# A change to a kernel

A Trainium2 kernel in Tile. Each change is traced through the code before it is run; then its result is given, and at the end why.

## The inputs

From the reference program:

~~~python
D_MODEL = 1024
BATCH = 1
SEQ = 512
DEPTH = 2
GRID_W = 64
HEAD_DIM = 64
Q_BLOCK = 128
ROPE_THETA = 10000.0
EPS = 1e-6
A_HEADS = 8
A_KV_HEADS = 2
B_HEADS = 8
B_Q_RANK = 384
B_KV_RANK = 256
B_NOPE = 64
B_ROPE = 32
B_V = 64
C_HEADS = 16
C_WIN_ROWS = 8
C_WIN_COLS = 16
D_FF = 4 * D_MODEL
A_Q = A_HEADS * HEAD_DIM
A_KV = A_KV_HEADS * HEAD_DIM
EVEN_SPLITS = (A_Q, A_Q + A_KV, A_Q + 2 * A_KV, A_Q + 2 * A_KV + B_Q_RANK,
               A_Q + 2 * A_KV + B_Q_RANK + B_KV_RANK)
EVEN_IN = A_Q + 2 * A_KV + B_Q_RANK + B_KV_RANK + B_ROPE
MIX_WIDTH = A_HEADS * HEAD_DIM + B_HEADS * B_V
C_WIDTH = C_HEADS * HEAD_DIM
N_EVEN = (DEPTH + 1) // 2
N_ODD = DEPTH // 2
kernel_name = "hybrid_gqa_mla_natten_encoder"
_drawn_inputs = setup_inputs
def setup_inputs(seed: int = 0) -> dict:
    key = jax.random.key(seed)
    ks = jax.random.split(key, 20)
    def w(k, shape, fan_in):
        return jax.random.normal(k, shape, jnp.float32) * (fan_in ** -0.5)
    def gain(k, shape):
        return 1.0 + 0.05 * jax.random.normal(k, shape, jnp.float32)
    return {
        "x": jax.random.normal(ks[0], (BATCH, SEQ, D_MODEL), jnp.float32),
        "norm_mix": gain(ks[1], (DEPTH, D_MODEL)),
        "ev_w_in": w(ks[2], (N_EVEN, D_MODEL, EVEN_IN), D_MODEL),
        "ev_a_q_norm": gain(ks[3], (N_EVEN, HEAD_DIM)),
        "ev_a_k_norm": gain(ks[4], (N_EVEN, HEAD_DIM)),
        "ev_b_q_norm": gain(ks[5], (N_EVEN, B_Q_RANK)),
        "ev_b_w_uq": w(ks[6], (N_EVEN, B_Q_RANK, B_HEADS * (B_NOPE + B_ROPE)), B_Q_RANK),
        "ev_b_kv_norm": gain(ks[7], (N_EVEN, B_KV_RANK)),
        "ev_b_w_ukv": w(ks[8], (N_EVEN, B_KV_RANK, B_HEADS * (B_NOPE + B_V)), B_KV_RANK),
        "ev_w_out": w(ks[9], (N_EVEN, MIX_WIDTH, D_MODEL), MIX_WIDTH),
        "od_w_qkv": w(ks[10], (N_ODD, D_MODEL, 3 * C_WIDTH), D_MODEL),
        "od_rpb": 0.1 * jax.random.normal(ks[11], (N_ODD, C_HEADS, 2 * C_WIN_ROWS - 1, 2 * C_WIN_COLS - 1), jnp.float32),
        "od_w_out": w(ks[12], (N_ODD, C_WIDTH, D_MODEL), C_WIDTH),
        "norm_ffn": gain(ks[13], (DEPTH, D_MODEL)),
        "ffn_w_up": w(ks[14], (DEPTH, D_MODEL, D_FF), D_MODEL),
        "ffn_w_down": w(ks[15], (DEPTH, D_FF, D_MODEL), D_FF),
        "final_norm": gain(ks[16], (D_MODEL,)),
    }
def setup_inputs(seed=0):
    import zlib
    import numpy as np
    out = dict(_drawn_inputs(seed))
    spreads = {}
    factors = {'norm_mix': 3.628,
     'ev_a_q_norm': 8.0,
     'ev_a_k_norm': 8.0,
     'ev_b_q_norm': 8.0,
     'ev_b_kv_norm': 8.0,
     'od_rpb': 7.032}
    for name, (base, spread) in spreads.items():
        noise = np.random.default_rng([zlib.crc32(name.encode()), seed]).standard_normal(out[name].shape)
        drawn = base * np.exp(spread * noise) if base else spread * noise
        out[name] = __import__('jax').numpy.asarray(drawn.astype(out[name].dtype))
    for name, factor in factors.items():
        out[name] = (out[name] * factor).astype(out[name].dtype)
    return out
~~~

## The kernel

This version passes the check below. Parts that the changes do not touch are left out, as marked.

~~~python
import math
from contextlib import ExitStack
import concourse.bass as bass
import concourse.tile as tile
from concourse import mybir
from concourse._compat import with_exitstack
F32 = mybir.dt.float32
F32R = mybir.dt.float32r
I32 = mybir.dt.int32
AF = mybir.ActivationFunctionType
ALU = mybir.AluOpType
AX = mybir.AxisListType
PSUM = bass.MemoryType.PSUM
S = 512
D = 1024
P = 128
KD = D // P
FF = 4 * D
EPS = 1e-6
NEG = -1e30
NSLOT = 30
ROWS = 8
COLS = 64
C_ID, C_I1, C_I2, C_ROPE = 0, 128, 178, 182
N_CST = C_ROPE + 4 * S
def f32(ap):
    return ap.bitcast(F32)
@with_exitstack
def encoder_kernel(ctx: ExitStack, tc: tile.TileContext, ins, out, dbg=None):
    nc = tc.nc
    PE, ACT, DVE, POOL, SP = nc.tensor, nc.scalar, nc.vector, nc.gpsimd, nc.sync
    big = ctx.enter_context(tc.tile_pool(name="big", bufs=1))
    wp = ctx.enter_context(tc.tile_pool(name="wp", bufs=3))
    scp = ctx.enter_context(tc.tile_pool(name="scp", bufs=6))
    pp = ctx.enter_context(tc.tile_pool(name="pp", bufs=5))
    tp = ctx.enter_context(tc.tile_pool(name="tp", bufs=6))
    ps = ctx.enter_context(tc.tile_pool(name="ps", bufs=1, space=PSUM))
    dr = ctx.enter_context(tc.tile_pool(name="dr", bufs=1, space=bass.MemoryType.DRAM))
    free = list(range(NSLOT))
    def take(n=1):
        assert len(free) >= n, "out of slots"
        got = [free.pop(0) for _ in range(n)]
        return got
    def give(*slots):
        free.extend(slots)
    cnt = [0]
    def nm(s):
        cnt[0] += 1
        return f"{s}_{cnt[0]}"
    class Slot:
        def __init__(self, dt=F32R):
            self.i = take()[0]
            self.t = big.tile([P, 1024], dt, tag=f"a{self.i}", name=nm("a"))
        def pair(self):
            return self.t.rearrange("p (a b) -> p a b", a=2)
        def free(self):
            give(self.i)
    def bank(tag, bufs):
        return ps.tile([P, 512], F32, tag=tag, bufs=bufs, name=nm(tag))
    def mmb():
        return bank("mm", 3)
    def sbk():
        return bank("s", 2)
    def stb():
        return bank("t", 2)
    def ob():
        return bank("o", 1)
    def scratch(dt=F32):
        return scp.tile([P, 512], dt, tag="sc", name=nm("sc"))
    def tiny(n, dt=F32):
        return tp.tile([P, n], dt, tag=f"ti{n}", name=nm("ti"))
    def keep(shape, dt, name):
        return big.tile(shape, dt, tag=name, name=name)
# ... lines 74 to 86 left out
    w_in = ins["ev_w_in"][0]
    def load_x(q, z=None):
        a, m = (0, 256) if z is None else (128 * z, 128)
        SP.dma_start(xq[q].t.rearrange("p (j d) -> p j d", j=4)[:, :, a : a + m],
                     xv[:, :, 256 * q + a : 256 * q + a + m])
# ... lines 92 to 98 left out
    POOL.dma_start(gs.t[48:56, 0:P], ins["final_norm"].rearrange("(k p) -> k p", p=P))
    def idle_work(n, b=None):
        b = b or ob()
        for _ in range(n):
            PE.matmul(b[:, 0:P], ones, ones, start=True, stop=True)
# ... lines 104 to 109 left out
    def gmix(l, k):
        return gT[:, 8 * l + k : 8 * l + k + 1]
    def gffn(l, k):
        return gT[:, 16 + 8 * l + k : 17 + 8 * l + k]
    def gfin(k):
        return gT[:, 32 + k : 33 + k]
    def rsqrt_steps(v, n, then):
        y = tiny(n)
        yi = y.bitcast(I32)
        DVE.tensor_scalar(yi, v.bitcast(I32), 1, None, op0=ALU.logical_shift_right)
        DVE.tensor_scalar(yi, yi, -1, 0x5F3759DF, op0=ALU.mult, op1=ALU.add)
        hv = tiny(n)
        DVE.tensor_scalar(hv, v, -0.5, 1.0, op0=ALU.mult, op1=ALU.mult)
        def newton(y, left):
            a = tiny(n)
            DVE.tensor_tensor(a, y, y, op=ALU.mult)
            DVE.tensor_tensor(a, a, hv, op=ALU.mult)
            y2 = tiny(n)
            DVE.scalar_tensor_tensor(y2, a, 1.5, y, op0=ALU.add, op1=ALU.mult)
            if left:
                soon(lambda: newton(y2, left - 1))
            else:
                then(y2)
        newton(y, 2)
    def rsqrt(v, n):
        got = []
        rsqrt_steps(v, n, got.append)
        return got[0]
    def chunk(parts, nk, ncol, heads=None, eng=None, first=False):
        raw = wp.tile([P, 1024], F32, tag="raw", bufs=4, name=nm("raw"))
        r3 = raw[:, 0 : nk * ncol].rearrange("p (k n) -> p k n", k=nk)
        for lo, n, src in parts:
            dst = r3[:, :, lo : lo + n]
            if len(src.shape) == 3:
                SP.dma_start(dst, src)
            else:
                for k in range(nk):
                    SP.dma_start(dst[:, k].rearrange("p (z m) -> p z m", z=src.shape[2]), src[:, k])
        hi = wp.tile([P, 1024], F32R, tag="whi", name=nm("whi"))
        lo_ = wp.tile([P, 1024], F32R, tag="wlo", name=nm("wlo"))
# ... lines 150 to 152 left out
        def low(to, src, high):
            z = lambda: (eng or DVE).tensor_tensor(to, src, f32(high), op=ALU.subtract)
            if eng:
                z()
            else:
                lows.append(z)
        if heads is None:
            if first:
                DVE.tensor_copy(hi[:, 0:m], raw[:, 0:m])
# ... lines 162 to 173 left out
        return v(hi), v(lo_), lows
    def rows(w, k0, nk):
        return w[k0 * P : (k0 + nk) * P, :].rearrange("(k p) n -> p k n", p=P)
    asked, ready, low_parts = [], [], []
    AHEAD = 2
    def plan(*spec, make=None):
        asked.append((make or chunk, spec))
        return len(asked) - 1
    def weights(i, ahead=AHEAD):
        while len(ready) < min(i + ahead + 1, len(asked)):
            make, spec = asked[len(ready)]
            hi, lo, lows = make(*spec)
            ready.append((hi, lo))
            low_parts.append(lows)
            give_low(len(ready) - fixed[0])
        give_low(i + 1)
        return ready[i]
    fixed = [0]
    given = [0]
    def give_low(n):
        while given[0] < n:
            for z in low_parts[given[0]]:
                z()
            given[0] += 1
    off_d, off_a = [], []
    def soon(z, later=None):
        if fixed[0]:
            (off_d if later is None else later).append(z)
        else:
            z()
    def soon_a(z):
        soon(z, off_a)
    def take_up(later, n=99):
        todo = later[:n]
        del later[:n]
        for z in todo:
            z()
    def catch_up():
        take_up(off_d)
        take_up(off_a)
    def finish_off():
        while off_d or off_a:
            catch_up()
    SEVEN = [(0, 0), (2, 2), (4, 5), (3, 3), (5, 4), (6, 1), (1, 6)]
    def seven_chunk(w, k0, c0):
        raw = wp.tile([P, 1024], F32, tag="raw", bufs=4, name=nm("raw"))
        SP.dma_start(raw[:, 0:512].rearrange("p (k n) -> p k n", k=2), rows(w, k0, 2)[:, :, c0 : c0 + 256])
        r = raw.rearrange("p (b n) -> p b n", n=P)
        POOL.tensor_tensor(r[:, 6], r[:, 0], r[:, 1], op=ALU.subtract)
        POOL.tensor_tensor(r[:, 4:6], r[:, 2:3].to_broadcast([P, 2, P]), r[:, 0:7:6], op=ALU.add)
        POOL.tensor_tensor(r[:, 7], r[:, 3], r[:, 5], op=ALU.subtract)
        hi = wp.tile([P, 1024], F32R, tag="whi", name=nm("whi"))
        lo = wp.tile([P, 1024], F32R, tag="wlo", name=nm("wlo"))
        ACT.activation(hi[:, 0:896], raw[:, 128:1024], AF.Copy)
        return hi, lo, [lambda: DVE.tensor_tensor(lo[:, 0:896], raw[:, 128:1024], f32(hi[:, 0:896]),
                                                  op=ALU.subtract)]
    class Seven:
        def __init__(self, nk):
            self.slots = {}
            self.raw = {}
            self.np = nk // 2
        def number(self, kp, b):
            return 3 * kp + b if b < 3 else 3 * self.np + 4 * kp + b - 3
        def at(self, kp, b):
            q = self.number(kp, b)
            return self.slots[q // 2].t.rearrange("p (q z n) -> p q z n", q=2, z=2)[:, q % 2]
        def sums(self, kp, raw):
            t = Slot(F32)
            self.raw[kp] = raw, t
            r, t_ = (s_.t.rearrange("p (b n) -> p b n", n=256) for s_ in (raw, t))
            POOL.tensor_tensor(t_[:, 0:2], r[:, 0:1].to_broadcast([P, 2, 256]), r[:, 1:3], op=ALU.subtract)
            POOL.tensor_tensor(t_[:, 2], r[:, 2], t_[:, 0], op=ALU.subtract)
            POOL.tensor_tensor(t_[:, 3], r[:, 3], t_[:, 2], op=ALU.subtract)
        def split(self, kp):
            for b in range(7):
                i = self.number(kp, b) // 2
                if i not in self.slots:
                    self.slots[i] = Slot()
            raw, t = self.raw.pop(kp)
            r, t_ = (s_.t.rearrange("p (b n) -> p b n", n=256) for s_ in (raw, t))
            b = 0
            while b < 7:
                q = self.number(kp, b)
                n = 2 if b in (3, 5) or (b < 2 and q % 2 == 0) else 1
                s_ = r[:, 1 + b : 1 + b + n] if b < 3 else t_[:, b - 3 : b - 3 + n]
                if n == 1:
                    d = self.at(kp, b)
                    hi, lo, s_ = d[:, 0], d[:, 1], s_[:, 0]
                else:
                    q = self.number(kp, b)
                    d = self.slots[q // 2].t.rearrange("p (q z n) -> p q z n", q=2, z=2)
                    hi, lo = d[:, :, 0], d[:, :, 1]
                ACT.activation(hi, s_, AF.Copy)
                DVE.tensor_tensor(lo, s_, f32(hi), op=ALU.subtract)
                b += n
            raw.free()
            t.free()
        def free(self):
            for s_ in self.slots.values():
                s_.free()
        def plan(self, w, c0, k0=0):
            return [plan(w, k0 + 2 * kp, c0, make=seven_chunk) for kp in range(self.np)]
        def run(self, ids, evac):
            bk = group(4)
            half = lambda b, z: b[:, 256 * z : 256 * z + 256]
            dst = [(0, 0), (1, 1), (1, 0), (2, 1), (2, 0), (3, 1), (3, 0)]
            for kp in range(self.np):
                hi, lo = weights(ids[kp])
                for n, ((a, b), (i, z)) in enumerate(zip(SEVEN, dst)):
                    x = self.at(kp, b)
                    wh, wl = (y[:, P * a : P * a + P] for y in (hi, lo))
                    o = half(bk[i], z)
                    PE.matmul(o, wh, x[:, 0], start=kp == 0 and n in (0, 1, 3, 5), stop=False, skip_group_check=True)
                    PE.matmul(o, wh, x[:, 1], start=False, stop=False, skip_group_check=True)
                    PE.matmul(o, wl, x[:, 0], start=False, stop=kp == self.np - 1, skip_group_check=True)
                    yield 0.355
            w_ = Slot(F32)
            r = w_.t.rearrange("p (b n) -> p b n", n=256)
            two = lambda b: b.rearrange("p (b n) -> p b n", n=256)
            ACT.activation(r[:, 1], half(bk[0], 0), AF.Copy)
            DVE.tensor_tensor(r[:, 0:4:3], r[:, 1:2].to_broadcast([P, 2, 256]), two(bk[1]), op=ALU.add)
            DVE.tensor_tensor(r[:, 1:3], r[:, 0:1].to_broadcast([P, 2, 256]), two(bk[2]), op=ALU.add)
            DVE.tensor_tensor(r[:, 0], r[:, 1], half(bk[2], 1), op=ALU.add)
            DVE.tensor_tensor(r[:, 1:3], r[:, 1:3], two(bk[3]), op=ALU.add)
            if not evac(w_):
                w_.free()
    flip = [0]
    def group(n):
        flip[0] ^= 1
        if flip[0]:
            return [sbk(), stb(), stb(), ob()][:n]
        return [mmb(), mmb(), mmb(), sbk()][:n]
    MM3 = 0.69
    def product(w, k0, xk, cols, evac, banks=None, kstep=2, stride=None, eng=None, order=None):
        nk = len(xk)
        runs = []
# ... lines 310 to 315 left out
        offs = [sum(m for _, m in cols[:j]) for j in range(len(cols))]
        ids = []
        for kk in range(0, nk, kstep):
            n = min(kstep, nk - kk)
            if len(runs) > 1 and stride:
                src = w[(k0 + kk) * P : (k0 + kk + n) * P, :].rearrange("(k p) (z m) -> p k z m", p=P, m=stride)
                parts = [(0, ncols, src[:, :, 0 : len(runs), runs[0][1] : runs[0][1] + runs[0][2]])]
            else:
                src = rows(w, k0 + kk, n)
                parts = [(o, m, src[:, :, c : c + m]) for o, c, m in runs]
            ids.append(plan(parts, n, ncols, None, eng))
        def run():
            bk = (banks or group)(len(cols))
            def one(kk, k, j):
                hi, lo = weights(ids[kk // kstep])
                x, o, m = xk[kk + k], offs[j], cols[j][1]
                mm3(bk[j][0:m, :], hi[:, k, o : o + m], lo[:, k, o : o + m], x[:, 0, :], x[:, 1, :],
                    kk + k == 0, kk + k == nk - 1)
            for kk in range(0, nk, kstep):
                n = min(kstep, nk - kk)
                last = kk + kstep >= nk
                for a in range(len(cols) if last else n):
                    for b in range(n if last else len(cols)):
                        one(kk, *((b, order[a] if order else a) if last else (a, b)))
                        yield MM3
                    if last:
                        j = order[a] if order else a
                        evac(j, bk[j][0 : cols[j][1], :])
        return run()
    def three(n):
        return [mmb() for _ in range(n)]
    def tiles(c0, n):
        return [(c0 + o, min(P, n - o)) for o in range(0, n, P)]
    def dense(w, xk, col0, ncols, evac, k0=0):
        for _ in product(w, k0, xk, tiles(col0, ncols), evac):
            pass
    class Fill:
        def __init__(self):
            self.q, self.credit = [], 0.0
        def add(self, name, gen):
            self.q.append((name, gen))
        def step(self):
            try:
                self.credit -= next(self.q[0][1])
            except StopIteration:
                self.q.pop(0)
        def run(self, us):
            self.credit += us
            while self.q and self.credit > 0:
                self.step()
            if not self.q:
                self.credit = 0.0
        def until(self, name):
            while any(n == name for n, _ in self.q):
                self.step()
            self.credit = min(self.credit, 0.0)
    fill = Fill()
    def mm3(o, wh, wl, xh, xl, first, last):
        PE.matmul(o, wh, xh, start=first, stop=False)
        PE.matmul(o, wh, xl, start=False, stop=False)
        PE.matmul(o, wl, xh, start=False, stop=last)
    def split_g(src, g, dst):
        ACT.activation(dst[:, 0, :], src, AF.Copy, scale=g)
        soon(lambda: DVE.scalar_tensor_tensor(dst[:, 1, :], src, g, f32(dst[:, 0, :]), op0=ALU.mult,
                                              op1=ALU.subtract))
    def sumsq_acc(k, acc, eng=None):
        sq = acc if k == 0 else scratch()
        ACT.activation(sq, hT[:, k, :], AF.Square)
        if k:
            (eng or POOL).tensor_tensor(acc, acc, sq, op=ALU.add)
    def compact_r(acc):
        b = stb()
        for i in range(4):
            PE.matmul(b[:, i : i + 1], acc[:, i * P : (i + 1) * P], ones[:, 0:1], start=True, stop=True)
        v = tiny(4)
        DVE.tensor_scalar(v, b[:, 0:4], 1.0 / D, EPS, op0=ALU.mult, op1=ALU.add)
        return rsqrt(v, 4)
    def bcast_cols(col_ap, nparts, bk):
        for i in range(4):
            PE.transpose(bk[0:nparts, i * P : (i + 1) * P], col_ap(i), ident)
    X = [Slot() for _ in range(KD)]
    acc = pp.tile([P, S], F32, tag="p", name=nm("acc"))
    def make_x(k):
        b = stb()
        for j in range(4):
            o = 256 * j + P * (k % 2)
            PE.transpose(b[:, j * P : (j + 1) * P], xq[k // 2].t[:, o : o + P], ident)
        bt = b.rearrange("p (r c) -> p c r", r=ROWS)
        x3 = X[k].t.rearrange("p (a c r) -> p a c r", a=2, r=ROWS)
        g = gmix(0, k)
        ACT.activation(x3[:, 0], bt, AF.Copy, scale=g)
        DVE.scalar_tensor_tensor(x3[:, 1], bt, g, f32(x3[:, 0]), op0=ALU.mult, op1=ALU.subtract)
        DVE.tensor_copy(hT[:, k, :].rearrange("p (c r) -> p c r", r=ROWS), bt)
    XP = [s_.pair() for s_ in X]
    sw16 = [q ^ 16 for q in range(32)]
    sw8 = [q ^ 8 for q in range(32)]
    def rope(src, cos, sin, mask, n=P, far=False):
        sh = scratch()
        if far:
# ... lines 415 to 436 left out
        DVE.tensor_scalar(v, v, 1.0, EPS, op0=ALU.mult, op1=ALU.add)
# ... lines 438 to 441 left out
    QA = []
    def stat(src, idx, total, lhs, bk, n):
        sq = scratch()
        ACT.activation(sq, src, AF.Square)
        PE.matmul(bk[0:n, :], lhs, sq, start=idx == 0, stop=idx == total - 1)
    def ind1(t):
        return cst[:, C_I1 + 10 * t : C_I1 + 10 * t + 10]
    def ind2(t):
        return cst[:, C_I2 + 2 * t : C_I2 + 2 * t + 2]
    QS = [Slot(F32) for _ in range(2)]
    def ev_q(t, b):
        stat(b, t, 4, ind1(t)[:, 0:8], hold["stq"], 8)
        ACT.activation(QS[t // 2].t[:, S * (t % 2) : S * (t % 2) + S], b, AF.Copy, scale=gT[:, 45:46])
    def rope_q(t):
        QA.append(Slot())
        src = QS[t // 2].t[:, S * (t % 2) : S * (t % 2) + S]
        if t:
            hold["rope"] = rope(src, cosA, sinA, sw16, far=True)
            return
        rt = rope(src, cosA, sinA, sw16)
        q = QA[t].pair()
        for e in range(2):
            a, z = 64 * e, 64 * (1 - e)
            ACT.activation(q[a : a + 64, e, :], rt[a : a + 64, :], AF.Copy)
            DVE.tensor_tensor(q[z : z + 64, e, :], rt[a : a + 64, :], f32(q[a : a + 64, e, :]), op=ALU.subtract)
# ... lines 467 to 469 left out
        held = tc.keep_in_program_order
        held(DVE.tensor_tensor(rt, rt, sh, op=ALU.add))
# ... lines 472 to 482 left out
    KA = [Slot() for _ in range(2)]
    VA = Slot()
# ... lines 485 to 502 left out
        DVE.tensor_tensor(kn, krot, bk, op=ALU.mult)
# ... lines 504 to 509 left out
    def ev_va(b):
        vs = scratch()
        ACT.activation(vs, b, AF.Copy)
        tb = stb()
        for i in range(4):
            PE.transpose(tb[:, i * P : (i + 1) * P], vs[:, i * P : (i + 1) * P], ident)
        for i in range(4):
            src = tb[:, i * P : (i + 1) * P].rearrange("p (v e) -> p v e", v=2)
            ACT.activation(VAv[:, i, :, 0:64], src, AF.Copy, scale=r0[:, i : i + 1])
            DVE.scalar_tensor_tensor(VAv[:, i, :, 64:128], src, r0[:, i : i + 1], f32(VAv[:, i, :, 0:64]),
                                     op0=ALU.mult, op1=ALU.subtract)
    def ev_cq(t, b):
        stat2(0, t, 2, b)
        cqS.append(Slot())
        split_g(b, gT[:, 40 + t : 41 + t], cqS[t].pair())
    def ev_ckv(t, b):
        stat2(1, t, 1, b)
        ckS.append(Slot())
        split_g(b, gT[:, 43 + t : 44 + t], ckS[t].pair())
    sqs = [None, None]
    def stat2(z, t, last, b):
        if t == 0:
            sqs[z] = Slot(F32)
        sq = sqs[z].t
        if t == 0:
            ACT.activation(sq[:, 0:512], b, AF.Square)
        else:
            ACT.activation(sq[:, 512:1024], b, AF.Square)
            POOL.tensor_tensor(sq[:, 0:512], sq[:, 0:512], sq[:, 512:1024], op=ALU.add)
    def q_scales():
        rs = stats_to_tok(hold["stq"], 8, "rsQ")
        sc = keep([P, 4, 8], F32, "scA")
        DVE.tensor_scalar(sc, rs, -0.125, 1.0, op0=ALU.mult, op1=ALU.mult)
        hold["scA"] = sc
    mt0 = [512, 640, 0, 128, 256, 384]
    banks = [mmb() for _ in range(3)] + [sbk(), sbk(), ob()]
    W = {}
    def load_w(k):
        hi, lo, lows = chunk([(0, 768, rows(w_in, k, 1)[:, :, 0:768])], 1, 768, first=k == 0)
        for z in lows:
            z()
        W[k] = hi, lo
    def use_w(k, m):
        hi, lo = (z[:, 0, mt0[m] : mt0[m] + P] for z in W[k])
        mm3(banks[m], hi, lo, XP[k][:, 0, :], XP[k][:, 1, :], k == 0, k == KD - 1)
# ... lines 555 to 577 left out
    for s_ in xq:
# ... lines 579 to 600 left out
    def ev_kr(b):
        kc, kl = scratch(), scratch()
        ACT.activation(kl[0:32, :], b[32:64, :], AF.Copy)
        DVE.tensor_tensor(kc[0:32, :], b[0:32, :], kl[0:32, :], op=ALU.add)
        kr = rope(kc, cosB, sinB, sw8, 32)
        bk = stb()
        bcast_cols(lambda i: r0[:, i : i + 1].to_broadcast([P, 32]), 32, bk)
        DVE.tensor_tensor(kr[0:32, :], kr[0:32, :], bk[0:32, :], op=ALU.mult)
        kp = kst.pair()
        ACT.activation(kp[0:32, 0, :], kr[0:32, :], AF.Copy)
        DVE.tensor_tensor(kp[0:32, 1, :], kr[0:32, :], f32(kp[0:32, 0, :]), op=ALU.subtract)
# ... lines 612 to 614 left out
        raw = scratch()[:, 0 : 32 * KD].rearrange("p (k n) -> p k n", k=KD)
# ... lines 616 to 640 left out
        for s_ in X:
            s_.free()
        yield 1.5
    w_uq, w_ukv = ins["ev_b_w_uq"][0], ins["ev_b_w_ukv"][0]
    def split(src, dst, then=lambda: None):
        def low():
            DVE.tensor_tensor(dst[:, 1, :], src, f32(dst[:, 0, :]), op=ALU.subtract)
            then()
        ACT.activation(dst[:, 0, :], src, AF.Copy)
        soon(low)
    QKV = [dict(Q=[], K=[], V=[]) for _ in range(2)]
    def projB(g, last):
        Q, K, V = (QKV[g][z] for z in "QKV")
# ... lines 654 to 656 left out
        def q_part():
            CQ = [s_.pair() for s_ in cqS]
# ... lines 659 to 682 left out
        def k_part():
            CK = [s_.pair() for s_ in ckS]
# ... lines 685 to 702 left out
        def v_part():
            CK = [s_.pair() for s_ in ckS]
# ... lines 705 to 732 left out
    w_out = ins["ev_w_out"][0]
    def out_proj(w, k0, ok, cols, name):
        def ev(j, b):
            m = cols[j]
            DVE.tensor_tensor(hT[:, m, :], hT[:, m, :], b, op=ALU.add)
        gen = product(w, k0, ok, [(P * m, P) for m in cols], ev, three if name else None)
        if name:
            return name, gen
        for _ in gen:
            pass
    O = []
    def fold(o, e):
        if e == 0:
            hold["pair"] = scratch()
        a, c, pair = 64 * e, scratch(), hold["pair"]
        ACT.activation(c[0:64, :], o[64:128, :], AF.Copy)
        def add():
            DVE.tensor_tensor(pair[a : a + 64, :], o[0:64, :], c[0:64, :], op=ALU.add)
            if e:
                O.append(Slot())
                soon_a(lambda o=O[-1]: split(pair, o.pair()))
        soon(add)
    def fixed_order():
        return tc.manual_schedule(engines={mybir.EngineType.PE, mybir.EngineType.Activation, mybir.EngineType.DVE,
                                           mybir.EngineType.Pool})
    def attend(heads, step):
        late_t, late_v = [], []
        def transpose(h, i, p):
            if i % 2 == 0:
                h["pt"] = Slot(), Slot()
            h3, l3 = (s_.t.rearrange("p (k q) -> p k q", k=4)[:, :, (i % 2) * P : (i % 2 + 1) * P] for s_ in h["pt"])
            tb = stb()
            for k in range(4):
                PE.transpose(tb[:, k * P : (k + 1) * P], p[:, k * P : (k + 1) * P], ident)
            t3 = tb.rearrange("p (k q) -> p k q", k=4)
            ACT.activation(h3, t3, AF.Copy)
            DVE.tensor_tensor(l3, t3, f32(h3), op=ALU.subtract)
            if i % 2:
                late_v.append((h, i // 2, h["pt"]))
        def values(h, half, pt):
            if half == 0:
                h["o"] = ob()
            o = h["o"]
            for k in range(4):
                for n, m in enumerate(pt):
                    PE.matmul(o[:, 256 * half : 256 * half + 256], h["vlhs"](k), m.t[:, 256 * k : 256 * k + 256],
                              start=k == 0 and n == 0, stop=k == 3 and n == 1, skip_group_check=True)
            for s_ in pt:
                s_.free()
            if half:
                fold(o, h["e"])
                h["after"]()
        def scores(h, i):
# ... lines 786 to 791 left out
            p = pp.tile([P, 512], F32, tag="p", name=nm("p"))
# ... lines 793 to 819 left out
            def done(i, t=t, e=e):
                if e == 1 and t < 3 and i == 0:
                    sum_q(t + 1)
                if i == 3 and e:
                    QA[t].free()
                    if t % 2:
                        KA[t // 2].free()
# ... lines 827 to 829 left out
    def heads_B(g):
        fill.until(f"v{g}")
        Q, K, V = (QKV[g][z] for z in "QKV")
        vv = [s_.t.rearrange("p (i h e) -> p i h e", i=2, h=4) for s_ in V]
        for j in range(4):
            q, k = Q[j].pair(), K[j].pair()
            def passes(i, q=q, k=k):
                ts = slice(i * P, (i + 1) * P)
                return [(q[0:96, 0, ts], k[0:96, 0, :]), (q[0:96, 1, ts], k[0:96, 0, :]),
                        (q[0:96, 0, ts], k[0:96, 1, :])]
            def done(i, j=j):
                if i == 3:
                    Q[j].free()
                    K[j].free()
            def after(j=j):
                if j == 3:
                    for s_ in V:
                        s_.free()
            yield dict(e=j % 2, done=done, after=after, scale=lambda i: hold["scB"][:, i : i + 1], passes=passes,
                       vlhs=lambda kt, j=j: vv[kt // 2][:, kt % 2, j, :])
    rate = {"A": 1.5, 0: 1.5, 1: 0.75}
    def all_heads():
        yield from heads_A()
        yield from heads_B(0)
        yield from heads_B(1)
    count = [0]
    def step(h, i):
        n = count[0]
        count[0] += 1
        if n == 35:
            ok = [s_.pair() for s_ in O]
            assert len(ok) == 4
            fill.add(*out_proj(w_out, 0, ok, [0, 1, 2], "out"))
            projB(1, True)
            fill.add(*out_proj(w_out, 0, ok, [3, 4, 5], "out"))
            fill.add(*out_proj(w_out, 0, ok, [6, 7], "out"))
        fill.run(1.5)
# ... lines 867 to 869 left out
    fill.add("z", latents())
    projB(0, False)
    attend(all_heads(), step)
    fill.until("out")
    ok = [s_.pair() for s_ in O[4:]]
    flip[0] = 1
    for c in range(2):
        out_proj(w_out, 4, ok, [4 * c + j for j in range(4)], None)
    for s_ in O:
        s_.free()
    O.clear()
    SIZES = (6, 8, 6, 12), (6, 10, 8, 8)
    def first_product(l):
        w = ins["ffn_w_up"][l]
        X = [Slot() for _ in range(KD)]
        acc = pp.tile([P, S], F32, tag="p", name=nm("acc"))
# ... lines 886 to 889 left out
        U, R = [], []
        rb = keep([P, S], F32, "rb")
        state = dict(c=SIZES[l][0], ids=None, plain=False)
        x7 = Seven(KD)
        def ev(j, b):
            U.append(Slot())
            t = scratch()
            DVE.scalar_tensor_tensor(t, b, 0.0, rb, op0=ALU.max, op1=ALU.mult)
            uu = scratch()
            ACT.activation(uu, t, AF.Square)
            split(uu, U[-1].pair())
        def norm():
            r = compact_r(acc)
            bk = stb()
            bcast_cols(lambda i: r[:, i : i + 1].to_broadcast([P, P]), P, bk)
            ACT.activation(rb, bk, AF.Copy)
        def x_sums(kp):
            raw = Slot(F32)
            for z in range(2):
                k = 2 * kp + z
                DVE.scalar_tensor_tensor(raw.t[:, S * z : S * z + S], hT[:, k, :], gffn(l, k), rb, op0=ALU.mult,
                                         op1=ALU.mult)
            x7.sums(kp, raw)
        def raw_evac(w_):
            ACT.activation(w_.t, w_.t, AF.Relu)
            ACT.activation(w_.t, w_.t, AF.Square)
            R.append(w_)
            return True
        def pair_evac(w_):
            raw_evac(w_)
            R.pop()
            for z in range(2):
                U.append(Slot())
                split(w_.t[:, S * z : S * z + S], U[-1].pair())
        def plain():
            four = product(w, 0, xp, tiles(0, 512), ev, lambda n: [mmb(), mmb(), mmb(), sbk()])
            two = product(w, 0, xp, tiles(512, 256), ev, lambda n: [sbk(), ob()], kstep=4)
            for n, _ in enumerate(four):
                if n == (11 if l == 0 else 13):
                    norm()
                if n == 14:
                    x_sums(0)
                    x_sums(1)
            for n, _ in enumerate(two):
                if n == 4:
                    x_sums(2)
                if n == 6:
                    x_sums(3)
            flip[0] = 1
            for s_ in X:
                s_.free()
            state["plain"] = True
        def later(c, n):
            if (c, n) in ((0, 2), (0, 10), (0, 18), (1, 4)):
                x7.split({(0, 2): 0, (0, 10): 1, (0, 18): 2, (1, 4): 3}[c, n])
        def ahead():
            state["ids"] = x7.plan(w, P * state["c"])
        def stage(n, raw=0):
            if not state["plain"]:
                plain()
            left = n + raw - len(U)
            while left:
                i = state["ids"]
                state["c"] += 2
                left -= 2
                if left:
                    ahead()
                for _ in x7.run(i, pair_evac if left >= raw else raw_evac):
                    pass
            if state["c"] == 32:
                x7.free()
            got = list(U), list(R)
            U.clear()
            R.clear()
            return got
        return stage, ahead, later
    def mlp(l):
        stage, ahead, later = first_product(l)
        w = ins["ffn_w_down"][l]
        k0 = 0
        for z, n in enumerate(SIZES[l][:3]):
            raw = SIZES[l][3] if z == 2 else 0
            U, R = stage(n, raw)
            up = [s_.pair() for s_ in U]
            def ev(m, b):
                DVE.tensor_tensor(hT[:, m, :], hT[:, m, :], b, op=ALU.add)
            gens = [product(w, k0, up, tiles(512 * c, 512), lambda j, b, c=c: ev(4 * c + j, b)) for c in range(2)]
            k0 += n
            if raw:
                u7 = Seven(raw)
                ids = [u7.plan(w, 256 * m, k0) for m in range(4)]
                u7.sums(0, R[0])
            else:
                ahead()
            every = 8 * n // u7.np if raw else 0
            for c, gen in enumerate(gens):
                for i, _ in enumerate(gen):
                    if z == 0:
                        later(c, i)
                    if raw:
                        kp, at = divmod(4 * n * c + i, every)
                        if at == 0 and kp + 1 < u7.np:
                            u7.sums(kp + 1, R[kp + 1])
                        if at == 2 and kp < u7.np:
                            u7.split(kp)
            for s_ in U:
                s_.free()
        for m in range(4):
            def evac(w_):
                h2 = hT[:, 2 * m : 2 * m + 2, :]
                DVE.tensor_tensor(h2, h2, w_.t.rearrange("p (z n) -> p z n", z=2), op=ALU.add)
            for _ in u7.run(ids[m], evac):
                pass
        u7.free()
    mlp(0)
    bx = dr.tile([16, 2, P, 256], F32, name="bx")
    R = Slot(F32)
    Fi = Slot(F32)
    Fe = Slot(F32)
    rpb = ins["od_rpb"][0]
    for qr in range(8):
        SP.dma_start(R.t[16 * qr : 16 * qr + 16, 0:248],
                       rpb.rearrange("h a b -> h (a b)")[:, (7 - qr) * 31 : (7 - qr) * 31 + 248])
    POOL.memset(Fi.t[:, 0:376], NEG)
    POOL.memset(Fe.t[:, 256:512], NEG)
    rv = R.t[:, 0:248].rearrange("p (k d) -> p d k", d=31)
    POOL.tensor_copy(Fi.t[:, 0:376].rearrange("p (j k) -> p j k", k=8)[:, 15:31, :], rv[:, 7:23, :])
    POOL.tensor_copy(Fe.t[:, 0:248].rearrange("p (j k) -> p j k", k=8), rv)
    bxv = bx.rearrange("h t (c r) k -> t c r h k", r=8)
    for c in range(16):
        SP.dma_start(bxv[0, c].rearrange("r h k -> r h k"), Fi.t[:, (15 - c) * 8 : (15 - c) * 8 + 256])
        v, off = (1, (7 - c) * 8) if c < 8 else (0, (23 - c) * 8)
        SP.dma_start(bxv[1, c][:, :, 128 * v : 128 * v + 128], Fe.t[:, off : off + 128])
        SP.dma_start(bxv[1, c][:, :, 128 - 128 * v : 256 - 128 * v], Fe.t[:, 256:384])
    R.free()
    Fi.free()
    Fe.free()
    X = [Slot() for _ in range(KD)]
    acc = pp.tile([P, S], F32, tag="p", name=nm("acc"))
    for k in range(KD):
        split_g(hT[:, k, :], gmix(1, k), X[k].pair())
    XP = [s_.pair() for s_ in X]
    w_qkv = ins["od_w_qkv"][0]
    def rows_r1():
        r1 = keep([P, 4], F32, "r1")
        DVE.tensor_copy(r1, compact_r(acc))
        bk = stb()
        bcast_cols(lambda i: r1[:, i : i + 1].to_broadcast([P, P]), P, bk)
        rb = keep([P, S], F32, "rb")
        ACT.activation(rb, bk, AF.Copy)
        hold["r1"], hold["rb"] = r1, rb
    PC = [{} for _ in range(8)]
    def projC(t):
        def ev(j, b):
            d = PC[t]
            n_ = scratch()
            if j == 0:
# ... lines 1047 to 1049 left out
                def up():
                    SP.dma_start(f32(ka[64:128, :, :]), f32(ka[0:64, :, :]))
                def down():
                    for z in range(2):
                        POOL.dma_start(f32(kb[64 * z : 64 * z + 64, :, :]), f32(ka[64:128, :, :]))
                    soon(up)
                soon_a(lambda: split(n_, ka, down))
            else:
# ... lines 1058 to 1063 left out
                def high():
                    ACT.activation(q[:, 0, :], n_, AF.Copy)
                    soon(low)
                def low():
                    DVE.tensor_tensor(lo, n_, f32(q[:, 0, :]), op=ALU.subtract)
                    POOL.dma_start(f32(q[0:64, 1, :]), f32(q[64:128, 0, :]))
                    POOL.dma_start(f32(q[64:128, 1, :]), f32(lo[64:128, :]))
                    soon(last)
                def last():
                    SP.dma_start(f32(q[64:128, 0, :]), f32(lo[0:64, :]))
                soon_a(high)
        return product(w_qkv, 0, XP, [(D * z + P * t, P) for z in range(2)], lambda j, b: ev(1 - j, b),
                       lambda n: [mmb() for _ in range(n)], kstep=4, stride=D, order=(1, 0))
    VC = {}
    def valuesC(g, banks):
        ids = [plan([(0, 256, rows(w_qkv, kk, 4)[:, :, 2 * D + 256 * g : 2 * D + 256 * g + 256])], 4, 256)
               for kk in (0, 4)]
        def run():
            bk = banks()
            VC[g] = []
            def one(c, k, i):
                hi, lo = (w[:, k, :] for w in weights(ids[c]))
                o = bk[i // 2][:, 256 * (i % 2) : 256 * (i % 2) + 256]
                x = XP[4 * c + k][:, :, i * P : (i + 1) * P]
                first = c == 0 and k == 0 and i % 2 == 0
                PE.matmul(o, x[:, 0], hi, start=first, stop=False, skip_group_check=True)
                PE.matmul(o, x[:, 0], lo, start=False, stop=False, skip_group_check=True)
                PE.matmul(o, x[:, 1], hi, start=False, stop=c == 1 and k == 3, skip_group_check=True)
            for k in range(4):
                for i in range(4):
                    one(0, k, i)
                    yield 0.355
            for i in range(4):
                for k in range(4):
                    one(1, k, i)
                    yield 0.355
                if i % 2:
                    VC[g].append(Slot())
                    v = VC[g][-1].t.rearrange("p (i h e) -> p i h e", i=2, h=4)
                    for ii in range(2):
                        src = bk[i // 2][:, 256 * ii : 256 * ii + 256].rearrange("p (h e) -> p h e", h=4)
                        r = hold["r1"][:, i - 1 + ii : i + ii]
                        ACT.activation(v[:, ii, :, 0:64], src, AF.Copy, scale=r)
                        soon(lambda v=v, ii=ii, src=src, r=r: DVE.scalar_tensor_tensor(
                            v[:, ii, :, 64:128], src, r, f32(v[:, ii, :, 0:64]), op0=ALU.mult, op1=ALU.subtract))
        return run()
    def attend_C(step):
        late = [None]
        def unit(h, u, s, first):
            d, e = h["d"], h["e"]
            q, k = d["Q"].pair(), d["K"][e].pair()
            if u < 3:
                lh = q[:, e, 128 + 128 * u : 256 + 128 * u]
                rh = [k[:, z, 128 * u : 128 * u + 256] for z in range(2)]
            else:
                lh = q[:, e, 0:128]
                rh = [k[:, z, :].rearrange("p (a b) -> p a b", b=128)[:, 0:4:3, :] for z in range(2)]
            for n in range(2):
                PE.matmul(s, lh, rh[n], start=first and n == 0, stop=n == 1, skip_group_check=True)
        def norm(p, tt):
            DVE.reciprocal(tt[:, 2:3], tt[:, 1:2])
            POOL.tensor_scalar(p, p, tt[:, 2:3], 1.0, op0=ALU.mult, op1=ALU.mult)
        def scores(h, us):
            sb = sbk()
            pt = pp.tile([P, 512], F32, tag="p", name=nm("p"))
# ... lines 1129 to 1134 left out
                DVE.tensor_tensor_reduce(h[u], sb[:, 256 * n : 256 * n + 256], h["bias"][:, 0 if u < 3 else 1, :],
                                         op0=ALU.add, op1=ALU.min, scale=-1.0, scalar=3e38, accum_out=tt[:, 0:1])
                got.append((h[u], tt))
            return got
        def turn(h, parts, c0, lo, w):
            pth, ptl = h["pt"]
            b = stb()
            for col, u, z in parts:
                PE.transpose(b[:, col : col + 128], h[u][:, 128 * z : 128 * z + 128], ident)
            ACT.activation(pth.t[:, lo : lo + 448], b[:, c0 : c0 + 448], AF.Copy)
            weigh(w)
            DVE.tensor_tensor(ptl.t[:, lo : lo + 448], b[:, c0 : c0 + 448], f32(pth.t[:, lo : lo + 448]),
                              op=ALU.subtract)
        def weigh(w):
            for p, tt in w:
                ACT.activation(p, p, AF.Exp, bias=tt[:, 0:1], scale=-1.0, accum_out=tt[:, 1:2])
# ... lines 1151 to 1168 left out
        def rest(w, us, ripe):
            fill.run(us)
            catch_up()
            if ripe:
                finish(ripe)
            fill.run(us)
            for x in w:
                norm(*x)
            catch_up()
            fill.run(us)
            catch_up()
        prev = ripe = None
        for n in range(16):
# ... lines 1182 to 1187 left out
            h["bias"] = scp.tile([P, 2, 256], F32, tag="bias", bufs=2, name=nm("bias"))
# ... lines 1189 to 1217 left out
    for n, _ in enumerate(first):
# ... lines 1219 to 1223 left out
    for _ in second:
# ... lines 1225 to 1232 left out
    LEAD, RATE_C = 11.0, 1.33
    def step(n):
        if n == 14:
            for s_ in X:
                s_.free()
        if n == 12:
            finish_off()
            assert len(O) == 5
            okC[:] = [s_.pair() for s_ in O]
            for x in rest:
                fill.add(*x)
# ... lines 1244 to 1253 left out
    for s_ in O:
        s_.free()
    O.clear()
    def last_mlp(l):
        stage, ahead, later = first_product(l)
        H = []
        G = []
        ss = keep([P, 8], F32, "ss")
        ov = out.rearrange("b (r c) d -> (b c) r d", r=ROWS)
        def half(j, c):
            return H[j].t[:, S * c : S * c + S]
        def add(j, c, b):
            DVE.tensor_tensor(half(j, c), half(j, c), b, op=ALU.add)
        def squares(j, c):
            sq = scratch()
            ACT.activation(sq, half(j, c), AF.Square, accum_out=ss[:, 4 * c + j : 4 * c + j + 1])
        def first_half(j):
            squares(j, 0)
            DVE.tensor_scalar(ss[:, j : j + 1], ss[:, j : j + 1], 1.0 / D, EPS, op0=ALU.mult, op1=ALU.add)
            DVE.tensor_tensor(half(j, 0), half(j, 0), G[0].t[:, 0:S], op=ALU.mult)
        def last_half(j):
# ... lines 1275 to 1286 left out
            SP.dma_start(dst[:, :, S:], half(j, 1))
        def down(k0, c, up, tail):
            nk = len(up)
            ids = [plan([(0, S, rows(ins["ffn_w_down"][l], k0 + k, 2)[:, :, S * c : S * c + S])], 2, S)
                   for k in range(0, nk, 2)]
            def run():
                banks = group(4)
                def use(k, j):
                    wh, wl = (x[:, k % 2, :] for x in weights(ids[k // 2]))
                    uh, ul = (up[k][:, z, j * P : (j + 1) * P] for z in range(2))
                    PE.matmul(banks[j], uh, wh, start=k == 0, stop=False)
                    PE.matmul(banks[j], uh, wl, start=False, stop=False)
                    PE.matmul(banks[j], ul, wh, start=False, stop=k == nk - 1)
                for k in range(nk - tail):
                    for j in range(4):
                        use(k, j)
                        if k0 == 0:
                            later(c, 4 * k + j)
                        if k0 == 0 and j == 3:
                            i = k
                            b = stb() if flip[0] == 0 else mmb()
                            for q in range(4):
                                PE.transpose(b[:, q * P : (q + 1) * P], hT[:, 4 * c + q, i * P : (i + 1) * P], ident)
                            ACT.activation(half(i, c), b, AF.Copy)
                for j in range(4):
                    for k in range(nk - tail, nk):
                        use(k, j)
                        if k0 == 0:
                            later(c, 4 * (nk - tail) + tail * j + k - nk + tail)
                    add(j, c, banks[j])
                    if k0 + nk == 32:
                        (first_half, last_half)[c](j)
                        if c == 0 and j == 3:
                            ACT.activation(tiny(1), ones[:, 0:1], AF.Sqrt)
            return run
        k0 = 0
        for n in SIZES[l]:
            U, _ = stage(n)
# ... lines 1325 to 1365 left out
_INS = ["x", "norm_mix", "ev_w_in", "ev_a_q_norm", "ev_a_k_norm", "ev_b_q_norm", "ev_b_w_uq", "ev_b_kv_norm",
        "ev_b_w_ukv", "ev_w_out", "od_w_qkv", "od_rpb", "od_w_out", "norm_ffn", "ffn_w_up", "ffn_w_down",
        "final_norm"]
def kernel(**inputs):
# ... lines 1370 to 1374 left out
    for name in _INS + ["cst"]:
        a = np.ascontiguousarray(inputs[name] if name != "cst" else constants())
        arrays[f"in_{name}_dram"] = a
        aps[name] = nc.dram_tensor(f"in_{name}_dram", a.shape, mybir.dt.from_np(a.dtype), kind="ExternalInput").ap()
    out = nc.dram_tensor("out_0_dram", (1, S, D), F32, kind="ExternalOutput").ap()
# ... lines 1380 to 1384 left out
~~~

## The check

Each version is built for the chip and then run in the instruction-level simulator with its race detector on. The run must end, and the outputs must be finite and agree with the reference within bounds. A version can fail by a data race, a semaphore race, a deadlock, NaN or inf, wrong values, a read of memory that it has not written, or a refusal by the build. The simulator fills memory that was never written with NaN and refuses most reads of bytes that still belong to an earlier tile. Tile gives a tile its slot at its first write; tiles of one tag take their slots in the order in which the code first writes them, while other ready work may be reordered; a deadlock over slots is found when the kernel is built.

## Change 1, to the kernel above

~~~diff
--- before.py
+++ after.py
@@ -215,13 +215,13 @@
         while off_d or off_a:
             catch_up()
     SEVEN = [(0, 0), (2, 2), (4, 5), (3, 3), (5, 4), (6, 1), (1, 6)]
-    def seven_chunk(w, k0, c0):
+    def seven_chunk(w, k0, c0, last=None):
         raw = wp.tile([P, 1024], F32, tag="raw", bufs=4, name=nm("raw"))
         SP.dma_start(raw[:, 0:512].rearrange("p (k n) -> p k n", k=2), rows(w, k0, 2)[:, :, c0 : c0 + 256])
         r = raw.rearrange("p (b n) -> p b n", n=P)
         POOL.tensor_tensor(r[:, 6], r[:, 0], r[:, 1], op=ALU.subtract)
         POOL.tensor_tensor(r[:, 4:6], r[:, 2:3].to_broadcast([P, 2, P]), r[:, 0:7:6], op=ALU.add)
-        POOL.tensor_tensor(r[:, 7], r[:, 3], r[:, 5], op=ALU.subtract)
+        (last or POOL).tensor_tensor(r[:, 7], r[:, 3], r[:, 5], op=ALU.subtract)
         hi = wp.tile([P, 1024], F32R, tag="whi", name=nm("whi"))
         lo = wp.tile([P, 1024], F32R, tag="wlo", name=nm("wlo"))
         ACT.activation(hi[:, 0:896], raw[:, 128:1024], AF.Copy)
@@ -237,13 +237,15 @@
         def at(self, kp, b):
             q = self.number(kp, b)
             return self.slots[q // 2].t.rearrange("p (q z n) -> p q z n", q=2, z=2)[:, q % 2]
-        def sums(self, kp, raw):
+        def sums(self, kp, raw, pin=False):
             t = Slot(F32)
             self.raw[kp] = raw, t
             r, t_ = (s_.t.rearrange("p (b n) -> p b n", n=256) for s_ in (raw, t))
-            POOL.tensor_tensor(t_[:, 0:2], r[:, 0:1].to_broadcast([P, 2, 256]), r[:, 1:3], op=ALU.subtract)
-            POOL.tensor_tensor(t_[:, 2], r[:, 2], t_[:, 0], op=ALU.subtract)
-            POOL.tensor_tensor(t_[:, 3], r[:, 3], t_[:, 2], op=ALU.subtract)
+            for z in (POOL.tensor_tensor(t_[:, 0:2], r[:, 0:1].to_broadcast([P, 2, 256]), r[:, 1:3], op=ALU.subtract),
+                      POOL.tensor_tensor(t_[:, 2], r[:, 2], t_[:, 0], op=ALU.subtract),
+                      POOL.tensor_tensor(t_[:, 3], r[:, 3], t_[:, 2], op=ALU.subtract)):
+                if pin:
+                    tc.keep_in_program_order(z)
         def split(self, kp):
             for b in range(7):
                 i = self.number(kp, b) // 2
@@ -271,8 +273,8 @@
         def free(self):
             for s_ in self.slots.values():
                 s_.free()
-        def plan(self, w, c0, k0=0):
-            return [plan(w, k0 + 2 * kp, c0, make=seven_chunk) for kp in range(self.np)]
+        def plan(self, w, c0, k0=0, last=None):
+            return [plan(w, k0 + 2 * kp, c0, last, make=seven_chunk) for kp in range(self.np)]
         def run(self, ids, evac):
             bk = group(4)
             half = lambda b, z: b[:, 256 * z : 256 * z + 256]
@@ -942,8 +944,8 @@
         def later(c, n):
             if (c, n) in ((0, 2), (0, 10), (0, 18), (1, 4)):
                 x7.split({(0, 2): 0, (0, 10): 1, (0, 18): 2, (1, 4): 3}[c, n])
-        def ahead():
-            state["ids"] = x7.plan(w, P * state["c"])
+        def ahead(last=None):
+            state["ids"] = x7.plan(w, P * state["c"], last=last)
         def stage(n, raw=0):
             if not state["plain"]:
                 plain()
@@ -953,7 +955,7 @@
                 state["c"] += 2
                 left -= 2
                 if left:
-                    ahead()
+                    ahead(DVE if left <= raw else None)
                 for _ in x7.run(i, pair_evac if left >= raw else raw_evac):
                     pass
             if state["c"] == 32:
@@ -963,9 +965,37 @@
             R.clear()
             return got
         return stage, ahead, later
+    bx = dr.tile([16, 2, P, 256], F32, name="bx")
+    def bias_rows():
+        R, Fi, Fe = Slot(F32), Slot(F32), Slot(F32)
+        rpb = ins["od_rpb"][0]
+        for qr in range(8):
+            SP.dma_start(R.t[16 * qr : 16 * qr + 16, 0:248],
+                           rpb.rearrange("h a b -> h (a b)")[:, (7 - qr) * 31 : (7 - qr) * 31 + 248])
+            yield
+        POOL.memset(Fi.t[:, 0:376], NEG)
+        POOL.memset(Fe.t[:, 256:512], NEG)
+        rv = R.t[:, 0:248].rearrange("p (k d) -> p d k", d=31)
+        POOL.tensor_copy(Fi.t[:, 0:376].rearrange("p (j k) -> p j k", k=8)[:, 15:31, :], rv[:, 7:23, :])
+        POOL.tensor_copy(Fe.t[:, 0:248].rearrange("p (j k) -> p j k", k=8), rv)
+        for _ in range(6):
+            yield
+        bxv = bx.rearrange("h t (c r) k -> t c r h k", r=8)
+        for c in range(16):
+            SP.dma_start(bxv[0, c].rearrange("r h k -> r h k"), Fi.t[:, (15 - c) * 8 : (15 - c) * 8 + 256])
+            yield
+            v, off = (1, (7 - c) * 8) if c < 8 else (0, (23 - c) * 8)
+            SP.dma_start(bxv[1, c][:, :, 128 * v : 128 * v + 128], Fe.t[:, off : off + 128])
+            yield
+            SP.dma_start(bxv[1, c][:, :, 128 - 128 * v : 256 - 128 * v], Fe.t[:, 256:384])
+            yield
+        for s_ in (R, Fi, Fe):
+            s_.free()
+        yield
     def mlp(l):
         stage, ahead, later = first_product(l)
         w = ins["ffn_w_down"][l]
+        bias = bias_rows()
         k0 = 0
         for z, n in enumerate(SIZES[l][:3]):
             raw = SIZES[l][3] if z == 2 else 0
@@ -977,7 +1007,7 @@
             k0 += n
             if raw:
                 u7 = Seven(raw)
-                ids = [u7.plan(w, 256 * m, k0) for m in range(4)]
+                ids = [u7.plan(w, 256 * m, k0, DVE) for m in range(4)]
                 u7.sums(0, R[0])
             else:
                 ahead()
@@ -986,6 +1016,8 @@
                 for i, _ in enumerate(gen):
                     if z == 0:
                         later(c, i)
+                    if z == 1:
+                        next(bias, None)
                     if raw:
                         kp, at = divmod(4 * n * c + i, every)
                         if at == 0 and kp + 1 < u7.np:
@@ -1002,28 +1034,6 @@
                 pass
         u7.free()
     mlp(0)
-    bx = dr.tile([16, 2, P, 256], F32, name="bx")
-    R = Slot(F32)
-    Fi = Slot(F32)
-    Fe = Slot(F32)
-    rpb = ins["od_rpb"][0]
-    for qr in range(8):
-        SP.dma_start(R.t[16 * qr : 16 * qr + 16, 0:248],
-                       rpb.rearrange("h a b -> h (a b)")[:, (7 - qr) * 31 : (7 - qr) * 31 + 248])
-    POOL.memset(Fi.t[:, 0:376], NEG)
-    POOL.memset(Fe.t[:, 256:512], NEG)
-    rv = R.t[:, 0:248].rearrange("p (k d) -> p d k", d=31)
-    POOL.tensor_copy(Fi.t[:, 0:376].rearrange("p (j k) -> p j k", k=8)[:, 15:31, :], rv[:, 7:23, :])
-    POOL.tensor_copy(Fe.t[:, 0:248].rearrange("p (j k) -> p j k", k=8), rv)
-    bxv = bx.rearrange("h t (c r) k -> t c r h k", r=8)
-    for c in range(16):
-        SP.dma_start(bxv[0, c].rearrange("r h k -> r h k"), Fi.t[:, (15 - c) * 8 : (15 - c) * 8 + 256])
-        v, off = (1, (7 - c) * 8) if c < 8 else (0, (23 - c) * 8)
-        SP.dma_start(bxv[1, c][:, :, 128 * v : 128 * v + 128], Fe.t[:, off : off + 128])
-        SP.dma_start(bxv[1, c][:, :, 128 - 128 * v : 256 - 128 * v], Fe.t[:, 256:384])
-    R.free()
-    Fi.free()
-    Fe.free()
     X = [Slot() for _ in range(KD)]
     acc = pp.tile([P, S], F32, tag="p", name=nm("acc"))
     for k in range(KD):
~~~

### Trace

Step 1. The diff, in order.
- `seven_chunk` gets `last=None`. The subtraction into `r[:, 7]` (tag `raw`) can move from POOL to another engine.
- `sums` gets `pin=False`. Its three POOL operations become elements of a tuple, walked by a loop that may call `tc.keep_in_program_order`.
- `Seven.plan` takes `last` and puts it in the spec.
- `ahead` takes `last`, and `stage` calls `ahead(DVE if left <= raw else None)`.
- `bx` (DRAM) is created before `mlp`. The bias table code becomes the generator `bias_rows`, with three `Slot(F32)`, eight loads, two memsets, two copies and 48 stores.
- `mlp` creates `bias`, passes `DVE` to `u7.plan`, and calls `next(bias, None)` while `z == 1`.
- The inline block after `mlp(0)` is removed.

Step 2. Do the arguments land in the right places? `plan(w, k0 + 2 * kp, c0, last, make=seven_chunk)` stores the spec `(w, k0, c0, last)`, and `make(*spec)` matches `seven_chunk(w, k0, c0, last=None)`. Inside the method, the bare `plan` is the enclosing function, not the method. `u7.plan(w, 256 * m, k0, DVE)` fills `w, c0, k0, last`, and `x7.plan(w, P * state["c"], last=last)` keeps `k0=0`. The plain `ahead()` in `mlp` gives None, hence POOL. The specs of `chunk` are untouched.

Step 3. Is the moved subtraction legal, and is its input written? `r[:, 3]` and `r[:, 5]` are `[P, 128]` F32 in SBUF, both starting at partition 0, so the two-inputs-in-different-quadrants hazard cannot arise. `r[:, 3]` is column 384 to 511, loaded by the DMA into `raw[:, 0:512]`. `r[:, 5]` comes from the POOL line `r[:, 4:6]`, traced just before. The reader changes from POOL to DVE, and Tile tracks this read-after-write and makes the semaphore. The ACT copy of `raw[:, 128:1024]` is traced after all of them, so it gains a dependency on DVE instead of POOL. The arithmetic is the same fp32 subtraction.

Step 4. Can the DVE operation close a wait cycle? In `weights(i)`, chunk i+2 is made. `raw` has 4 buffers, so it needs chunk i-2 released, and the readers of that chunk are its ACT copy and its low. With `fixed[0]` zero, `give_low(len(ready) - fixed[0])` issues that low as soon as the chunk is made. `whi` and `wlo` have 3 buffers and need the matmuls of chunk i-1, which are traced earlier. The DVE subtraction itself waits for one DMA and one POOL operation, neither of which depends on later DVE work. No edge points forward. Whether `fixed[0]` is nonzero around `mlp(0)` is set in lines left out; the printed `mlp` code sets nothing.

Step 5. `sums`: does building a tuple reorder anything? Python evaluates its elements left to right, so `t_[:, 0:2]`, `t_[:, 2]`, `t_[:, 3]` are issued in the old order. The second reads `t_[:, 0]` and the third reads `t_[:, 2]`, both traced earlier. Every printed call omits `pin`, so no call to `keep_in_program_order` follows.

Step 6. Does the generator run to its end? Its yields are 8 after the loads, 6 idle, 16 x 3 = 48 in the store loop, and 1 after the frees: 63. For `z == 1`, `n` is 8. `product` with `kstep=2` and four columns yields 2 x 4 for kk = 0, 2, 4, then 4 x 2 for the last, making 32. Two products give 64 calls of `next`.
- Call 1: takes the three slots and issues load qr=0.
- Call 9: resumes after load qr=7, issues the memsets and both copies, stops at the first idle yield.
- Call 15: issues the first store, for c=0.
- Call 62: issues the third store of c=15.
- Call 63: frees the slots.
- Call 64: ends the generator, and the default None absorbs it.
One trip fewer than 63 would leave slots held; there is one to spare. `mlp` is called once, with l=0, so the table is written once.

Step 7. Are there three free slots in that window? The passing kernel gives a ceiling on what else is held. At `u7.split(4)` in z=2, the live set is 14 operand slots from kp 0 to 3 (numbers 0 to 11 and 18 to 33), the raw and t of kp 4 and 5 (4), U (6), and 4 new ones: 28. With `NSLOT = 30`, at most 2 other slots are live. In z=1 the set is x7 with 28 numbers (14 slots), U (8), and the new 3: 25, and with the 2 unknown ones 27. It fits. The stage of z=2 starts after call 63 and sees the old count.

Step 8. The slot indices now rotate differently. Can a tag `a{i}` wait for ever? `free` is called only after the last store is traced, and the slots taken at call 1 were given back by tiles whose accesses are all traced earlier. The tile releases depend on earlier work only. On SP, the first store waits for POOL copies, which wait for eight loads traced before it. Weight loads queued behind it are not needed by those POOL operations. Any POOL chunk operation in front of the memsets needs only loads traced earlier. No cycle appears.

Step 9. Are all stored bytes written? Fi is read at `(15 - c) * 8` to +256: c=0 gives 120 to 376, c=15 gives 0 to 256. The memset covers 0:376, and the copy then fills columns 120 to 248. Fe is read at `off`: c=0 gives 56 to 184, c=7 gives 0 to 128, c=8 gives 120 to 248, c=15 gives 64 to 192. The copy fills 0:248. The read 256:384 is under the memset of 256:512. R is filled 16 partitions at a time, 8 x 16 = 128. The two stores to `bxv[1, c]` cover 0:128 and 128:256, disjoint for either `v`, so missing order among them does no harm.

Step 10. Does moving `bx` lose its order against its reader? The tile keeps its name in the enclosing scope and is defined before `mlp(0)`. The Trainium skill's page on DMA says that two DMAs through one engine are not ordered and that only the completion semaphore orders a dependent DMA. Tile tracks the DRAM tile's accesses and makes that wait, and the writes still precede the loads of `h["bias"]` in the trace. The loads themselves are in left-out lines; whether those use `bxv` or `rpb`, no longer outer names, cannot be seen. The printed lines use neither outside the generator. `R` in `mlp` and in the generator are separate locals.

Step 11. Weighing. The riskiest new access is the interleaved slot use of R, Fi and Fe beside x7 and U. It is closed by the count of 25 plus at most 2 against 30, and by the frees on call 63 of 64. The DVE subtraction is closed by the tracked dependency on `r[:, 4:6]`. No fault was found, so the forecast is that the build succeeds and the outputs agree with the reference.

Verdict before the run: it passes the check (chance of passing: 92 in 100).

### Result

The version passed the check.

## Why change 1 passed

A near version deadlocked:

~~~text
DeadlockException: Deadlock detected!
Tile bias_1311_7309 (needed by I-7310, InstDMACopy from kernel.py::1199) is waiting for a slot of tag 'bias' of pool 'scp' (bufs=2); all of that tag's slots are held by bias_1267_7082, bias_1287_7175.
Tile a_1103_5874 (needed by I-5878, InstActivation from kernel.py::268) is waiting for a slot of tag 'a4' of pool 'big' (bufs=1); all of that tag's slots are held by a_991_5124.
Tile a_1110_5920 (needed by I-5925, InstActivation from kernel.py::268) is waiting for a slot of tag 'a14' of pool 'big' (bufs=1); all of that tag's slots are held by a_1025_5388.
[cut]
~~~

From that version to this one:

~~~diff
--- before.py
+++ after.py
@@ -1009,5 +1009,5 @@
                 u7 = Seven(raw)
                 ids = [u7.plan(w, 256 * m, k0, DVE) for m in range(4)]
-                u7.sums(0, R[0], True)
+                u7.sums(0, R[0])
             else:
                 ahead()
@@ -1022,5 +1022,5 @@
                         kp, at = divmod(4 * n * c + i, every)
                         if at == 0 and kp + 1 < u7.np:
-                            u7.sums(kp + 1, R[kp + 1], True)
+                            u7.sums(kp + 1, R[kp + 1])
                         if at == 2 and kp < u7.np:
                             u7.split(kp)
~~~

It holds because nothing that the change adds fixes an issue order. `sums` calls `tc.keep_in_program_order(z)` only under `if pin:`. The default is `pin=False`, and the calls `u7.sums(0, R[0])` and `u7.sums(kp + 1, R[kp + 1])` omit it. The three Pool subtractions are traced in the old order and stay free to be reordered with other ready work.

The near version differs only in passing `True` in those two calls, and its build deadlocked. Two waiting tiles have tags `a4` and `a14` of `big`, a pool with one buffer per tag. Both are needed by an `InstActivation` from one source line, likely the high copy in `split`. With `True`, `tc.keep_in_program_order(z)` is called on each of the three subtractions only after the tuple has traced all three. Likely the order that the pin fixes and the dependencies among the three blocked each other. The printed part of the message names neither a Pool instruction nor the whole cycle. The `bias` wait belongs to a much later tile and is likely a consequence.

The rule comes from the stated check and the message: tiles of one tag follow write order, other ready work may move, and a cycle over slots stops the build. The moved bias table keeps its own slots safe: 63 calls of `next` free them, and 64 are made.

On a chip. No chip run of this version is shown, and a pass in the simulator leaves that open.

The trace in hindsight. The forecast was right. Step 5 decided it: every printed call omits `pin`, so no pinning occurs. It did not ask what pinning would do, and step 11 ranked the slot count as the main risk instead.

Step 4 is false in "the readers of that chunk are its ACT copy and its low". A seven chunk's `raw` is also read by the Pool operations and by the moved subtraction, which reads `r[:, 3]` and `r[:, 5]`.

Step 3 is false in "it gains a dependency on DVE instead of POOL". The ACT copy of `raw[:, 128:1024]` also reads `r[:, 4:6]` and `r[:, 6]`, which POOL still writes, so the DVE dependency comes in addition and replaces POOL only for `r[:, 7]`.

The recounts hold: 63 yields, 64 calls, 25 slots plus at most 2, and 28 at `u7.split(4)`. The pass shows that neither the left-out `fixed[0]` setting in step 4 nor the left-out bias loads in step 10 break this version in the simulator, without showing what those lines hold. Step 8's claim that no cycle appears is borne out by the build.

To carry over. When a change adds an option that keeps chosen instructions in program order in a kernel with one-buffer slot tags, check which calls really switch it on, and for each pinned instruction find what depends on it and, at a first write of a tile, what must release its slot.
